# A change to a kernel

A Trainium2 kernel in Tile. Each change is traced through the code before it is run; then its result is given, and at the end why.

## The inputs

From the reference program:

~~~python
D_MODEL = 1024
BATCH = 1
SEQ = 256
DEPTH = 2
CTX_LEN = 256
GRID_W = 64
HEAD_DIM = 64
MIX_W = D_MODEL
A_HEADS = D_MODEL // (4 * HEAD_DIM)
A_DK = HEAD_DIM // 2
A_DV = HEAD_DIM
A_W = A_HEADS * HEAD_DIM
B_HEADS = 3 * D_MODEL // (8 * HEAD_DIM)
B_KV_HEADS = 2
B_W = B_HEADS * HEAD_DIM
B_KV_W = B_KV_HEADS * HEAD_DIM
C_HEADS = 3 * D_MODEL // (8 * HEAD_DIM)
C_W = C_HEADS * HEAD_DIM
WIN_H = 8
WIN_W = 16
Q_BLOCK = 128
ROPE_THETA = 10000.0
EPS = 1e-6
SPLIT_SIZES = (A_W, A_W, A_W, A_W, B_W, B_KV_W, B_KV_W, B_W, C_W, C_W, C_W, C_W)
IN_W = sum(SPLIT_SIZES)
N_MIXERS = 2
RMS_EPS = 1e-6
LN_EPS = 1e-5
GMLP_EXPAND = 2
GMLP_WIDTH = GMLP_EXPAND * D_MODEL
GMLP_CHUNK = 128
GMLP_GROUPS = 8
GMLP_GROUP_WIDTH = GMLP_WIDTH // GMLP_GROUPS
HEADS_PER_GROUP = D_MODEL // HEAD_DIM
DILATED_GROUPS = ((128, 1), (512, 4), (2048, 16))
N_DIL_GROUPS = len(DILATED_GROUPS)
ATTN_WIDTH = HEADS_PER_GROUP * HEAD_DIM
ATTN_BLOCK = 128
N_A_LAYERS = (DEPTH + 1) // 2
def setup_inputs(seed=0):
    out = dict(first_inputs(seed))
    for name, value in second_inputs(seed + 1).items():
        if name != "x":
            out[name + "_2"] = value
    return out
def setup_inputs(seed=0):
    import zlib
    import numpy as np
    out = dict(_drawn_inputs(seed))
    spreads = {}
    factors = {'norm_g': 4.282,
     'b_ada': 4.317,
     'diff_q_norm': 8.0,
     'diff_k_norm': 8.0,
     'lambda_q1': 5.256,
     'lambda_k1': 7.892,
     'lambda_q2': 8.0,
     'lambda_k2': 8.0,
     'diff_subln': 6.096,
     'gqa_q_norm': 8.0,
     'gqa_k_norm': 8.0,
     'nat_q_norm': 8.0,
     'nat_k_norm': 8.0,
     'nat_rpb': 8.0,
     'a_ln_b_2': 30.265,
     'norm_post_2': 4.885,
     'a_ln_g_2': 8.0,
     'a_b_s_2': 4.253}
    for name, (base, spread) in spreads.items():
        noise = np.random.default_rng([zlib.crc32(name.encode()), seed]).standard_normal(out[name].shape)
        drawn = base * np.exp(spread * noise) if base else spread * noise
        out[name] = jnp.asarray(drawn.astype(out[name].dtype))
    for name, factor in factors.items():
        out[name] = (out[name] * factor).astype(out[name].dtype)
    return out
~~~

## The kernel

This version passes the check below. Parts that the changes do not touch are left out, as marked.

~~~python
import math
from contextlib import ExitStack
import numpy as np
import concourse.bass as bass
import concourse.tile as tile
from concourse import mybir
from concourse.masks import make_identity
from concourse._compat import with_exitstack
F32 = mybir.dt.float32
F32R = mybir.dt.float32r
F16 = mybir.dt.float16
BF16 = mybir.dt.bfloat16
AF = mybir.ActivationFunctionType
ALU = mybir.AluOpType
AX = mybir.AxisListType
PSUM = bass.MemoryType.PSUM
P = 128
D = 1024
KC = D // P
EPS = 1e-6
LN_EPS = 1e-5
NEG = -1.0e30
BANKS = {"pj": 3, "sc": 2, "tr": 2}
NW, NRAW, NEARLY = 8, 3, 12
PSCALE = 2.0**14
PLAIN = ("", "", "", "")
HALF = ("", "g", "", "g")
MOST = ("g", "g", "", "g")
KINDS = ("A", "A", "B", "B", "C", "C", "C")
YCOL = (0, 128, 256, 448, 640, 768, 896)
class Line:
    def __init__(self):
        self.t = 0.0
        self.tasks = []
        self.free = {}
    def add(self, gen, delay=0.0, after=()):
        task = {"gen": gen, "at": self.t + delay, "delay": delay, "after": list(after), "done": None}
        self.tasks.append(task)
        return task
    def spend(self, us):
        self.t += us
    def at(self, task):
        if any(d["done"] is None for d in task["after"]):
            return None
        return max([task["at"]] + [d["done"] + task["delay"] for d in task["after"]])
    def step(self, task):
        try:
            d = next(task["gen"])
            task["after"] = []
            task["at"] = self.t + d
        except StopIteration:
            task["done"] = self.t
            self.tasks.remove(task)
    def poll(self):
        while True:
            for task in self.tasks:
                at = self.at(task)
                if at is not None and at <= self.t:
                    break
            else:
                return
            self.step(task)
    def finish(self, tasks):
        while [x for x in tasks if x["done"] is None]:
            at, _, task = min(
                (self.at(x), i, x) for i, x in enumerate(self.tasks) if self.at(x) is not None
            )
            self.t = max(self.t, at)
            self.step(task)
    def take(self, what, n, of):
        held = self.free.setdefault(what, [0.0] * of)
        held.sort()
        if held[n - 1] > self.t:
            return False
        held[:n] = [math.inf] * n
        return True
    def take_all(self, *wants):
        if any(sorted(self.free.setdefault(w, [0.0] * of))[n - 1] > self.t for w, n, of in wants):
            return False
        return all([self.take(*w) for w in wants])
    def give(self, what, n, later=0.0):
        held = self.free[what]
        for _ in range(n):
            held[held.index(math.inf)] = self.t + later
@with_exitstack
def tile_kernel(ctx, tc, a, out):
    nc = tc.nc
    per = ctx.enter_context(tc.tile_pool(name="per", bufs=1))
    wpool = ctx.enter_context(tc.tile_pool(name="wpool", bufs=1))
    sm = ctx.enter_context(tc.tile_pool(name="sm", bufs=1))
    hpool = ctx.enter_context(tc.tile_pool(name="hpool", bufs=1))
    scr = ctx.enter_context(tc.tile_pool(name="scr", bufs=1))
    psum = ctx.enter_context(tc.tile_pool(name="psum", bufs=1, space=PSUM))
    ident = per.tile([P, P], F32, name="ident")
    make_identity(nc, ident)
    mhalf = per.tile([P, 8], F32, name="mhalf")
    nc.gpsimd.memset(mhalf, -0.5)
    xs = per.tile([P, 2, D], F32, name="xs")
    ccol = per.tile([P, KC, 2], F32, name="ccol")
    gcols = per.tile([P, 2, KC], F32, name="gcols")
# ... lines 101 to 103 left out
    def urgent(n):
        def deco(f):
            def g(*p, **k):
                with tc.high_priority(n):
                    return f(*p, **k)
            return g
        return deco
    stage = [wpool, NRAW]
    def load_raw(src, q):
        pool, n = stage
        raw = pool.tile([P, 2, 512], F32, tag="raw", bufs=n, name="raw")
        w = src.shape[2]
        nk = 1024 // w
        flat = raw.rearrange("p k c -> p (k c)").rearrange("p (k c) -> p k c", c=w)
        nc.sync.dma_start(flat, src[:, nk * q : nk * q + nk, :])
        return raw
    def load_piece(src, q, how=""):
        w = src.shape[2]
        nk = 1024 // w
        flat = lambda t: t.rearrange("p k c -> p (k c)").rearrange("p (k c) -> p k c", c=w)
        raw = load_raw(src, q)
        hi = wpool.tile([P, 2, 512], F32R, tag="whi", bufs=NW, name="whi")
        lo = wpool.tile([P, 2, 512], F32R, tag="wlo", bufs=NW, name="wlo")
        if "v" in how:
            nc.vector.tensor_copy(hi, raw)
        else:
            nc.scalar.copy(hi, raw)
        if "g" in how:
            for j in range(2):
                nc.gpsimd.tensor_tensor(lo[:, j], raw[:, j], hi[:, j].bitcast(F32), ALU.subtract)
        else:
            nc.vector.tensor_tensor(lo, raw, hi.bitcast(F32), ALU.subtract)
        return [(flat(hi)[:, k], flat(lo)[:, k]) for k in range(nk)]
    def load_w(src, how=PLAIN):
        return [c for q in range(src.shape[2] // P) for c in load_piece(src, q, how[q])]
    def mm3(ps, act, tb, w, c0, c1, k0=0, first=True, last=True, ks=range(KC)):
        ahi, alo = act
        for k in ks:
# ... lines 142 to 151 left out
    def rstd_of(ss, n, scale, eps, tag):
        ms = sm.tile([P, 8], F32, tag=tag + "m", bufs=4, name="ms")
        nc.gpsimd.tensor_scalar(ms[:, :n], ss, scale, eps, ALU.mult, ALU.add)
        rs = sm.tile([P, 8], F32, tag=tag + "r", bufs=4, name="rs")
        nc.gpsimd.tensor_tensor(rs[:, :n], ms[:, :n], mhalf[:, :n], ALU.pow)
        return rs[:, :n]
    def s512(name):
        return scr.tile([P, 512], F32, tag="s512", bufs=3, name=name)
    def bank(tag, name, shape=(P, 512)):
        return psum.tile(list(shape), F32, tag=tag, bufs=BANKS[tag], name=name)
    po_bank = psum.tile([P, 2, 2, P], F32, name="po_bank")
    po_next = [0]
    def po_slot():
        po_next[0] ^= 1
        return po_bank[:, po_next[0]]
    def x_act():
        return tuple(hpool.tile([P, KC, 256], F32R, tag=f"hx{t}", name=f"hx{t}") for t in "hl")
    def row_rstd(x, vec=False):
        ss = sm.tile([P, 2], F32, tag="hss", bufs=4, name="hss")
        for hf in range(2):
            junk = scr.tile([P, 512], BF16, tag="sq", bufs=1, name="junk")
            xh = x[:, hf * 512 : (hf + 1) * 512]
            if vec:
                nc.vector.tensor_tensor_reduce(junk, xh, xh, 1.0, 0.0, ALU.mult, ALU.add, ss[:, hf : hf + 1])
            else:
                nc.scalar.activation(junk, xh, AF.Square, accum_out=ss[:, hf : hf + 1])
        sst = sm.tile([P, 1], F32, tag="hst", bufs=4, name="hst")
        nc.vector.tensor_tensor(sst, ss[:, 0:1], ss[:, 1:2], ALU.add)
        return rstd_of(sst, 1, 1.0 / D, EPS, "h")
# ... lines 181 to 184 left out
        ps = bank("tr", "hps", (P, 4, P))
# ... lines 186 to 198 left out
    def make_h_gain(tb, act, npre):
# ... lines 200 to 202 left out
        for hf in range(2):
# ... lines 204 to 212 left out
            nc.vector.tensor_tensor(lo[:, o, t], ps, hi[:, o, t].bitcast(F32), ALU.subtract)
    def row_halves(t, src):
        nc.sync.dma_start(t, src.partition_broadcast(P))
        return [t[:, hf * 512 : (hf + 1) * 512] for hf in range(2)]
    def y_to_act(c, tb, act, scale):
        hi, lo = act
        n = len(c)
        ps = bank("tr", "yps", (P, 4, P))
        for i, (src, _) in enumerate(c):
            nc.tensor.transpose(ps[:, i, :], src, ident)
        c0 = c[0][1]
        t = slice(tb * P, (tb + 1) * P)
        nc.scalar.mul(hi[:, c0 : c0 + n, t], ps[:, :n, :], scale)
        nc.vector.scalar_tensor_tensor(
            lo[:, c0 : c0 + n, t], ps[:, :n, :], scale, hi[:, c0 : c0 + n, t].bitcast(F32), ALU.mult, ALU.subtract
        )
    def split_v(dst, src, wk, eng=nc.vector):
        w = src.shape[-1]
        of = lambda t: t.rearrange("p (n m d) -> p n m d", m=dst.shape[2], d=64)
        v1, v2, v3 = (dst[:, :, :, i, :] for i in range(3))
        nc.scalar.copy(v1, of(src))
        r1 = of(wk.tile([P, 256], F32, tag="vr", bufs=1, name="vr")[:, :w])
        eng.tensor_tensor(r1, of(src), v1, ALU.subtract)
        nc.gpsimd.tensor_copy(v2, r1)
        nc.gpsimd.tensor_tensor(v3, r1, v2, ALU.subtract)
    @urgent(400)
    def softmax_t(pss, n, nm, sign, z, wk):
        nch = n // P
        pe = wk.tile([P, n], F32, tag="pe", bufs=2, name="pe")
        zs = [z] + [small(1, "zp", 4) for _ in pss[1:]]
        c = 0
        for ps, zz in zip(pss, zs):
# ... lines 245 to 249 left out
        pp = wk.tile([P, 2, n], F16, tag="pp", bufs=2, name="pp")
        nc.scalar.mul(pp[:, 0, :], pe, PSCALE)
        nc.vector.scalar_tensor_tensor(pp[:, 1, :], pe, PSCALE, pp[:, 0, :], ALU.mult, ALU.subtract)
        pt = wk.tile([P, 2, nch, P], F16, tag="pt", bufs=3, name="pt")
# ... lines 254 to 258 left out
    def scores(units):
        for i in range(3):
            for o, q, k in units:
                nc.tensor.matmul(o, q[i == 2], k[i == 1], start=(i == 0), stop=(i == 2))
    @urgent(80)
    def pv(ps, pt, vs):
        n = len(vs)
        for i, v in enumerate(vs):
            v = v.rearrange("p t d -> p (t d)")
            nc.tensor.matmul(ps, pt[:, 0, i, :], v[:, 0:128], start=(i == 0), stop=False)
            nc.tensor.matmul(ps[:, 64:128], pt[:, 0, i, :], v[:, 128:192], start=False, stop=False)
            nc.tensor.matmul(ps, pt[:, 1, i, :], v[:, 0:128], start=False, stop=(i == n - 1))
    def small(w, tag, bufs=4):
        return sm.tile([P, w], F32, tag=tag, bufs=bufs, name=tag)
    def first_block():
        with ExitStack() as st:
            pool = lambda name, **k: st.enter_context(tc.tile_pool(name=name, **k))
# ... lines 276 to 278 left out
            x1d = dr.tile([2, P, D], F32, name="x1d")
            def act_tiles(strm):
                if strm == "x":
                    return x_act()
                return tuple(hp.tile([P, KC, 256], F32R, tag=f"h{strm}{t}", name=f"h{strm}{t}") for t in "hl")
            H = {"x": act_tiles("x"), "c": act_tiles("c")}
            yc = [hp.tile([P, D], F32, name=f"yc{tb}") for tb in range(2)]
            ytok = [xs[:, 0, :], xs[:, 1, :], yc[0], yc[1]]
            consts = {}
            bcol = tb_.tile([P, 2, 3, KC], F32, name="bcol")
            nc.sync.dma_start(bcol, a["bcol"])
            nc.gpsimd.tensor_scalar(bcol[:, :, 1, :], bcol[:, :, 1, :], 1.0, None, ALU.add)
            th = tb_.tile([P, KC, 2], F32, name="cth")
            nc.scalar.activation(th, ccol, AF.Tanh, scale=0.5)
            csil = tb_.tile([P, KC, 2], F32, name="csil")
            nc.vector.scalar_tensor_tensor(csil, th, 1.0, ccol, ALU.add, ALU.mult)
            nc.vector.tensor_scalar(csil, csil, 0.5, None, ALU.mult)
            cst = tb_.tile([P, KC, 32], F32, name="cst")
            nc.vector.memset(cst, 0.0)
            nc.vector.tensor_copy(cst[:, :, 0:2], csil)
            sel = tb_.tile([P, 2], F32, name="sel")
            nc.vector.tensor_reduce(
                sel, ident.rearrange("p (a b) -> p b a", a=4)[:, 0:2, :], AX.X, ALU.add
            )
            mcol = [tb_.tile([P, 3, 2, KC], F32, name=f"mcol{l}") for l in range(2)]
            def ada(l, s):
                ps = bank("sc" if l == 0 and s < 4 else "pj", "adaps")
                for q in range(4):
                    raw = load_raw(a["w_ada"][l, s], q)
                    for k in (2 * q, 2 * q + 1):
                        r = slice(32 * (k % 4), 32 * (k % 4) + 32)
                        nc.tensor.matmul(
                            ps[r, :], cst[:, k, :], raw[:, k % 2, :], start=(k < 4), stop=(k >= 4)
                        )
                rows = s512("rows")
                nc.scalar.copy(rows, ps)
                cps = bank("tr", "cps", (P, 4, 2))
                for j in range(4):
                    nc.tensor.matmul(cps[:, j, :], rows[:, j * P : (j + 1) * P], sel, start=True, stop=True)
                k = slice(4 * (s % 2), 4 * (s % 2) + 4)
                o = mcol[l][:, s // 2, :, k].rearrange("p i k -> p k i")
                nc.vector.tensor_tensor(
                    o, cps, bcol[:, l, s // 2, k].unsqueeze(2).to_broadcast([P, 4, 2]), ALU.add
                )
                if s // 2 == 1:
                    nc.vector.tensor_tensor(
                        o, o, gcols[:, l, k].unsqueeze(2).to_broadcast([P, 4, 2]), ALU.mult
                    )
            def h_halves(l, blks, rstds, hfs):
                for hf in hfs:
                    for blk in blks:
                        act, i = (H["x"], 0) if blk < 2 else (H["c"], 1)
                        make_h_half(
                            ytok[blk], rstds[blk], hf, slice((blk % 2) * P, (blk % 2) * P + P), act,
                            mcol[l][:, 1, i, :], mcol[l][:, 0, i, :],
                        )
            def times_tab(eng, kd, out, x, tab, full=True):
                dd = 32 if kd == "A" else 64
                wq = 192 if kd == "B" else 128
                if full and kd != "B":
                    v = lambda t: t[:, 0:256].rearrange("p (a g d) -> p a g d", a=2, d=dd)
                    eng.tensor_tensor(
                        v(out), v(x), tab.unsqueeze(2).to_broadcast([P, 2, 128 // dd, dd]), ALU.mult
                    )
                    return
                for i, c0, c1 in ((0, 0, wq), (1, wq, 256)):
                    if i == 1 or full:
                        v = lambda t: t[:, c0:c1].rearrange("p (g d) -> p g d", d=dd)
                        eng.tensor_tensor(
                            v(out), v(x), tab[:, i : i + 1].to_broadcast([P, (c1 - c0) // dd, dd]), ALU.mult
                        )
            def slab_state(l, s, kd):
                vw = 64 if kd == "B" else 128
                qk = [wk.tile([P, 4, 2, P], F32R, tag="qk" + t, bufs=2, name="qk") for t in "hl"]
                qx = None
                if kd == "B":
                    qx2 = wk.tile([P, 2, 4, P], F32R, tag="aux", bufs=1, name="qx")
                    qx = [qx2[:, i] for i in range(2)]
                vt = wk.tile([P, 4, vw // 64, 3, 64], BF16, tag="vt", bufs=2, name="vt")
                bias = None
                if kd == "C":
                    bias = wk.tile([P, 2, 2, 256], F32, tag="aux", bufs=1, name="rpb")
                    for hh in range(2):
                        for tb in range(2):
                            nc.sync.dma_start(bias[:, hh, tb, :], a["rpb"][l, 2 * (s - 4) + hh, tb])
                return qk, qx, vt, bias, {}
            def project(l, s, kd, S, blk, w, tabs, gtab, subt):
# ... lines 366 to 377 left out
                pj = wk.tile([P, 512], F32, tag="ev", bufs=4, name="ev")
# ... lines 379 to 381 left out
                sq = scr.tile([P, 256], F32, tag="sq", bufs=1, name="sq")
# ... lines 383 to 388 left out
                if full:
                    tg = wk.tile([P, 192], F32, tag="tg", bufs=1, name="tg")
                    nc.scalar.activation(tg[:, :gw], pj[:, cg : cg + gw], AF.Tanh, scale=0.5)
                    gt_ = wk.tile([P, 192], F32, tag=f"gate{blk}", bufs=2 if blk < 2 else 1, name="gate")
                    nc.vector.scalar_tensor_tensor(
                        gt_[:, :gw], tg[:, :gw], 1.0, pj[:, cg : cg + gw], ALU.add, ALU.mult
                    )
                    if kd == "A":
                        nc.gpsimd.tensor_tensor(gt_[:, :gw], gt_[:, :gw], subt, ALU.mult)
                    gates[blk] = gt_
                split_v(vt[:, blk : blk + 1], pj[:, 256:cg], wk, nc.gpsimd)
                qn = pj
                qv = pj[:, c0:256].rearrange("p (g d) -> p g d", d=d)
                nc.vector.tensor_tensor(qv, qv, rs.unsqueeze(2).to_broadcast([P, ng, d]), ALU.mult)
                fin = wk.tile([P, 320], F32, tag="fin", bufs=2, name="fin")
                if strm == "x" and kd != "C":
                    t1 = wk.tile([P, 256], F32, tag="t1", bufs=1, name="t1")
                    t2 = wk.tile([P, 256], F32, tag="t2", bufs=1, name="t2")
                    times_tab(nc.vector, kd, t1, qn, tabs["cos", kd][:, tb])
                    times_tab(nc.gpsimd, kd, t2, qn, tabs["sin", kd][:, tb])
                    hv = lambda t, i: t[:, 0:256].rearrange(
                        "p (g two h) -> p g two h", two=2, h=d // 2
                    )[:, :, i, :]
                    for i in range(2):
                        nc.vector.tensor_tensor(hv(fin, i), hv(t1, i), hv(t2, 1 - i), ALU.add)
                else:
                    times_tab(nc.vector, kd, fin, qn, gtab[kd], full)
                if kd == "B":
                    nc.gpsimd.tensor_copy(fin[:, 256:320], fin[:, 192:256])
                wins = (0, 192, 128) if kd == "B" else (0, 128)
                tp = bank("tr", "tp", (P, 4, P))
# ... lines 420 to 429 left out
            def attend(l, s, kd, S, blk, lam):
# ... lines 431 to 443 left out
                for ip, pr in enumerate(prs):
# ... lines 445 to 474 left out
                    ov = wk.tile([P, 2, 64], F32, tag="ov", bufs=2, name="ov")
# ... lines 476 to 478 left out
                    if kd == "A":
# ... lines 480 to 482 left out
                        od = wk.tile([P, 64], F32, tag="od", bufs=2, name="od")
# ... lines 484 to 486 left out
                        oq = wk.tile([P, 64], F32, tag="oq", bufs=1, name="oq")
# ... lines 488 to 502 left out
            def h_all(l, blk):
                rs = {blk: row_rstd(ytok[blk])}
                h_halves(l, (blk,), rs, (0, 1))
            def y_out(ya, blk, cs_):
                yt = ytok[blk]
                y_to_act(
                    [(yt[:, c * P : (c + 1) * P], c) for c in cs_], blk % 2,
                    ya["x" if blk < 2 else "c"], 0.5 / PSCALE,
                )
            gd = [dr.tile([2, KC, P], F32, name=f"gd{l}") for l in range(2)]
            def gates_out(l):
                ps = bank("tr", "gps")
                nc.tensor.transpose(ps[0:16, 0:P], mcol[l][:, 2, :, :].rearrange("p i k -> p (i k)"), ident)
                g = s512("grow")[0:16, 0:P]
                nc.scalar.copy(g, ps[0:16, 0:P])
                nc.sync.dma_start(gd[l].rearrange("i k p -> (i k) p"), g)
            def gates_of(l, i):
                return row_halves(
                    scr.tile([P, D], F32, tag="rowb", bufs=1, name="gtb"), gd[l][i].rearrange("k p -> (k p)")
                )
            def residual(l, blk):
                if l == 0:
                    load_x((blk,))
                else:
                    nc.sync.dma_start(ytok[blk], x1d[blk])
            def out_proj(l, blk, ya, ws, gt):
                strm, tb = ("x", blk) if blk < 2 else ("c", blk - 2)
                for n in range(2):
                    c = slice(n * 512, (n + 1) * 512)
                    ps = bank("pj", "ops")
                    mm3(ps, ya[strm], tb, ws[n], 0, 512)
                    o = ytok[blk][:, c]
                    nc.vector.tensor_tensor(ps, ps, gt[n], ALU.mult)
                    nc.vector.tensor_tensor(o, o, ps, ALU.add)
                    if l == 0 and strm == "x":
                        nc.sync.dma_start(x1d[tb, :, c], o)
            def load_x(blks):
                for blk in blks:
                    src = a["x" if blk < 2 else "ctx"]
                    nc.sync.dma_start(ytok[blk], src[(blk % 2) * P : (blk % 2) * P + P, :])
            with tc.tile_pool(name="stage", bufs=1) as early:
                stage[:] = early, NEARLY
                ada(0, 2)
                load_x((2, 3))
                ada(0, 0)
                load_x((0, 1))
                rstds = {blk: row_rstd(ytok[blk], True) for blk in (2, 3, 0, 1)}
                h_halves(0, (2, 3, 0, 1), rstds, (0,))
                w0 = [c for q in range(2) for c in load_piece(a["w_in"][0, 0], q, "g" if q else "")]
                ada(0, 3)
                stage[:] = wpool, NRAW
                ada(0, 1)
                stage[:] = early, NEARLY
                h_halves(0, (2, 3, 0, 1), rstds, (1,))
                w0 += [c for q in range(2, 4) for c in load_piece(a["w_in"][0, 0], q, "g")]
                stage[:] = wpool, NRAW
            wk = pool("wk", bufs=1)
            for nm, w in (("cosA", 32), ("sinA", 32), ("cosB", 64), ("sinB", 64)):
                t = tb_.tile([P, 2, w], F32, name=nm)
                nc.sync.dma_start(t, a[nm])
                consts[nm] = t
            for l in range(2):
                gains = tb_.tile([P, 448], F32, tag="gains", name="gains")
                nc.sync.dma_start(gains, a["gains"][l].partition_broadcast(P))
                lamv = s512("lamv")[:, 0:128].rearrange("p (a d) -> p a d", a=4)
                nc.sync.dma_start(lamv, a["lams"][l].partition_broadcast(P))
                lam_init = 0.8 - 0.6 * math.exp(-0.3 * l)
                lp = tb_.tile([P, 2, 32], F32, tag="lp", name="lp")
                nc.vector.tensor_tensor(lp, lamv[:, 0:2, :], lamv[:, 2:4, :], ALU.mult)
                ld = tb_.tile([P, 2], F32, tag="ld", name="ld")
                nc.vector.tensor_reduce(ld, lp, AX.X, ALU.add)
                le = tb_.tile([P, 2], F32, tag="le", name="le")
                nc.scalar.activation(le, ld, AF.Exp)
                lam = tb_.tile([P, 1], F32, tag="lam", name="lam")
# ... lines 577 to 585 left out
                tabs = {}
                for kd, n, dd in (("A", 2, 32), ("B", 2, 64)):
                    for cn in ("cos", "sin"):
                        t = tb_.tile([P, 2, n, dd], F32, tag=cn + kd + "t", name=cn + kd + "t")
                        for tb in range(2):
                            nc.gpsimd.tensor_tensor(
                                t[:, tb],
                                consts[cn + kd][:, tb, :].unsqueeze(1).to_broadcast([P, n, dd]),
# ... lines 594 to 598 left out
                for s in range(7):
                    kd = KINDS[s]
                    w = w0 if l == 0 and s == 0 else load_w(a["w_in"][l, s], PLAIN if l else MOST)
                    S = slab_state(l, s, kd)
                    for blk in (2, 3):
                        project(l, s, kd, S, blk, w, tabs, gtab, subt)
                    if l == 0:
                        if s == 6:
# ... lines 607 to 616 left out
                    for blk in (0, 1):
                        project(l, s, kd, S, blk, w, tabs, gtab, subt)
                    if l == 0 and s < 6:
                        ada(1, s)
                    if l == 0 and s in (3, 4):
                        ada(0, s + 1)
                    if (l, s) in ((0, 4), (1, 0)):
                        gates_out(l)
# ... lines 625 to 627 left out
                if l == 0:
# ... lines 629 to 637 left out
                    gt = gates_of(l, 1)
                    for blk in (2, 3):
                        residual(l, blk)
                        out_proj(l, blk, ya, ws, gt)
                    gtx = gates_of(l, 0)
                    H["c"] = act_tiles("c")
# ... lines 644 to 653 left out
                else:
                    for blk in (0, 1):
                        y_out(ya, blk, (4, 5, 6))
                    gtx = gates_of(l, 0)
                    npre = row_halves(yc[0], a["npre"][0])
                    ws = [load_w(a["w_out"][l, n]) for n in range(2)]
                    hx = x_act()
# ... lines 661 to 667 left out
    def post_add(tb, parts, npost, dst=None):
        ssp = small(4, "pss", 2)
        ts = []
        for i, (ps, c) in enumerate(parts):
            w = ps.shape[-1]
            junk = scr.tile([P, 512], BF16, tag="sq", bufs=1, name="junk")
# ... lines 674 to 679 left out
        for t, (_, c) in zip(ts, parts):
            nc.vector.scalar_tensor_tensor(xs[:, tb, c], t, rs, xs[:, tb, c], ALU.mult, ALU.add)
            if dst is not None:
                nc.sync.dma_start(dst[tb * P : (tb + 1) * P, c], xs[:, tb, c])
    def row(t, src):
        nc.sync.dma_start(t, src.partition_broadcast(P))
        return t
    def gmlp(hx):
        with ExitStack() as st:
            pool = lambda name, **k: st.enter_context(tc.tile_pool(name=name, **k))
            wk = pool("gwk", bufs=1)
            gp = pool("gp", bufs=1)
            lng = gp.tile([P, 2048], F32, name="lng")
            nc.sync.dma_start(lng, a["ln_g"][0].partition_broadcast(P))
            lnb = gp.tile([P, 2048], F32, name="lnb")
            nc.sync.dma_start(lnb, a["ln_b"][0].partition_broadcast(P))
            bs = gp.tile([P, 8], F32, name="bs")
            nc.sync.dma_start(bs, a["b_s"])
            ws = gp.tile([P, 8, P], F32, name="ws")
# ... lines 699 to 704 left out
            vn = [gp.tile([P, 2048], F32, name=f"vn{tb}") for tb in range(2)]
            st6 = [gp.tile([P, 4, 6], F32, name=f"st6_{tb}") for tb in range(2)]
# ... lines 707 to 716 left out
            for tb in range(2):
                mv = sm.tile([P, 2], F32, tag="mv", bufs=2, name="mv")
# ... lines 719 to 725 left out
            ya = tuple(gp.tile([P, 16, 256], F32R, name=t) for t in ("yh", "yl"))
            for g in range(8):
                w = load_w(a["a_w_in"][4 + g])
                for tb in range(2):
# ... lines 730 to 735 left out
                    gu = wk.tile([P, 256], F32, tag="gu", bufs=2, name="gu")
                    nc.scalar.activation(gu, pj[:, 0:256], AF.Gelu)
                    tz = wk.tile([P, 256], F32, tag="tz", bufs=2, name="tz")
# ... lines 739 to 741 left out
                    y = wk.tile([P, 256], F32, tag="gy", bufs=2, name="gy")
                    nc.vector.tensor_tensor(y, gu, tz, ALU.mult)
                    y_to_act([(y[:, i * P : (i + 1) * P], 2 * g + i) for i in range(2)], tb, ya, 0.5)
            npost = row(gp.tile([P, D], F32, name="npost"), a["npost"][0])
# ... lines 746 to 752 left out
            for tb in range(2):
# ... lines 754 to 757 left out
                if tb == 0:
                    h2 = x_act()
                    npre = row_halves(gp.tile([P, D], F32, name="npre"), a["npre"][1])
                make_h_gain(tb, h2, npre)
            return h2
    def dilated(hx):
        with ExitStack() as st:
            pool = lambda name, **k: st.enter_context(tc.tile_pool(name=name, **k))
            wk = pool("dwk", bufs=1)
            dp = pool("dp", bufs=1)
            mask = dp.tile([P, 1152], F32, name="mask")
            nc.sync.dma_start(mask, a["dmask"])
            rope = {}
            for nm in ("cosD", "sinD"):
                rope[nm] = dp.tile([P, 2, 64], F32, name=nm)
                nc.sync.dma_start(rope[nm], a[nm])
            ya = tuple(dp.tile([P, KC, 256], F32R, name=t) for t in ("yh", "yl"))
            def proj(w, tb, n=512):
                pj = bank("pj", "pj")[:, :n]
                mm3(pj, hx, tb, w, 0, n)
                return pj
            def rotate(pj, w, tb):
                t2 = wk.tile([P, 512], F32, tag="t2", bufs=1, name="t2")[:, :w]
                fin = wk.tile([P, 512], F32, tag="fin", bufs=2, name="fin")[:, :w]
                v3 = lambda t: t.rearrange("p (g d) -> p g d", d=64)
                hv = lambda t, j: t.rearrange("p (g two h) -> p g two h", two=2, h=32)[:, :, j, :]
                tab = lambda nm: rope[nm][:, tb, :].unsqueeze(1).to_broadcast([P, w // 64, 64])
                for j in range(2):
                    st_ = rope["sinD"][:, tb, 32 * (1 - j) : 32 * (2 - j)].unsqueeze(1).to_broadcast([P, w // 64, 32])
                    nc.vector.tensor_tensor(hv(t2, j), hv(pj[:, :w], 1 - j), st_, ALU.mult)
                nc.vector.tensor_tensor(v3(fin), v3(pj[:, :w]), tab("cosD"), ALU.mult)
                nc.vector.tensor_tensor(fin, fin, t2, ALU.add)
                return fin
            def rotate_pe(fin, n, tb, qk, g0):
                tp = bank("tr", "tp", (P, 4, P))
                for i in range(n):
                    nc.tensor.transpose(tp[:, i, :], fin[:, i * P : (i + 1) * P], ident)
                line.spend(0.11 * n)
                hi, lo = (t[:, 2 * g0 : 2 * g0 + n, tb * P : (tb + 1) * P] for t in qk)
                nc.scalar.copy(hi, tp[:, :n, :])
                nc.vector.tensor_tensor(lo, tp[:, :n, :], hi.bitcast(F32), ALU.subtract)
                yield 1.6
            def attend(pr, tb, qk, v01, v2, gate, lead):
# ... lines 801 to 825 left out
                        ps, m = tiles[hh, ic], small(1, "nm")
# ... lines 827 to 877 left out
                yq = wk.tile([P, P], F32, tag="yq", bufs=2, name="yq")
                rz = small(2, "rz", 6)
                nc.vector.reciprocal(rz, z)
                ov = wk.tile([P, 2, 64], F32, tag="ov", bufs=2, name="ov")
# ... lines 882 to 892 left out
            def pair(pr, last):
                qk = [wk.tile([P, 6, 256], F32R, tag="qk" + t, bufs=2, name="qk") for t in "hl"]
                v01 = wk.tile([P, 2, 2, 2, 3, 64], BF16, tag="v01", bufs=2, name="v01")
                v2 = wk.tile([P, 2, 2, 3, 64], BF16, tag="v2", bufs=2, name="v2")
                turned, gates = {}, {}
                def qkv(i, tb):
                    pj = proj(ws[i], tb)
                    fin = rotate(pj, 512 if i == 0 else 256, tb)
                    if i == 1:
                        split_v(v01[:, :, tb], pj[:, 256:512], wk)
                    turned[i, tb] = line.add(rotate_pe(fin, 4 - 2 * i, tb, qk, 2 * i), 5.0)
                def vz(tb):
                    pj = proj(ws[2], tb, 256)
                    split_v(v2[:, tb : tb + 1], pj[:, :P], wk)
                    tg = wk.tile([P, P], F32, tag="tg", bufs=1, name="tg")
                    nc.scalar.activation(tg, pj[:, P:], AF.Tanh, scale=0.5)
                    gates[tb] = wk.tile([P, P], F32, tag=f"gate{tb}", bufs=2, name="gate")
# ... lines 910 to 927 left out
            npost = row(dp.tile([P, D], F32, name="npost"), a["npost"][1])
# ... lines 929 to 945 left out
    with tc.manual_schedule(engines={mybir.EngineType.PE}):
        dilated(hx)
def _slabs(w, c=512):
    k, n = w.shape
    return np.ascontiguousarray(w.reshape(k // P, P, n // c, c).transpose(2, 1, 0, 3))
def _first_columns():
    r = lambda o, n: list(range(o, o + n))
    cols = []
    for i in range(2):
        for o in (0, 256, 512, 768):
            cols += r(o + 128 * i, 128)
    for i in range(2):
        cols += r(1024 + 192 * i, 192) + r(1408 + 64 * i, 64) + r(1536 + 64 * i, 64) + r(1664 + 192 * i, 192)
    for i in range(3):
        for o in (2048, 2432, 2816, 3200):
            cols += r(o + 128 * i, 128)
    return np.array(cols)
def _axial(d):
    nf = d // 4
    inv = np.float32(10000.0) ** (-np.arange(nf, dtype=np.float32) / np.float32(nf))
    t = np.arange(256)
    row = (t // 64).astype(np.float32)
    col = (t % 64).astype(np.float32)
    ang = np.concatenate([row[:, None] * inv, col[:, None] * inv], axis=-1).astype(np.float32)
    return np.cos(ang), np.sin(ang)
def _tables(cos, sin, scale=1.0):
    f = lambda m: np.ascontiguousarray(m.reshape(2, P, -1).transpose(1, 0, 2).astype(np.float32))
    return f(np.concatenate([cos, cos], -1)), f(np.concatenate([sin, -sin], -1))
def _layout(inp):
    g = lambda n: np.asarray(inp[n])
    f32 = np.float32
    A = {}
    A["x"] = np.ascontiguousarray(g("x")[0])
    A["ctx"] = np.ascontiguousarray(g("ctx")[0])
    A["ccol"] = np.ascontiguousarray(np.stack([g("c")[0], g("c_ctx")], -1).reshape(KC, P, 2).transpose(1, 0, 2))
    A["gcols"] = np.ascontiguousarray(g("norm_g").reshape(2, KC, P).transpose(2, 0, 1))
    A["npre"] = np.ascontiguousarray(g("norm_pre_2"))
    A["w_ada"] = np.stack([_slabs(w) for w in g("w_ada")])
    A["bcol"] = np.ascontiguousarray(g("b_ada").reshape(2, 3, KC, P).transpose(3, 0, 1, 2))
    cols = _first_columns()
    A["w_in"] = np.stack([_slabs(w[:, cols]) for w in g("w_in")])
    A["w_out"] = np.stack([_slabs(w) for w in g("w_out")])
    gains = []
    for l in range(2):
        dq, dk, bq, bk = (g(n)[l] for n in ("diff_q_norm", "diff_k_norm", "gqa_q_norm", "gqa_k_norm"))
        nq, nk, sl = (g(n)[l] for n in ("nat_q_norm", "nat_k_norm", "diff_subln"))
        gains.append(
            np.concatenate([dq, dk, bq, bk, nq, nk, np.tile(sl, 2)])
# ... lines 994 to 1000 left out
    dr = r[None, :] - r[:, None] + 7
# ... lines 1002 to 1022 left out
        blk = lambda i, j: list(range(3072 * i + 1024 * j + 128 * p, 3072 * i + 1024 * j + 128 * p + 128))
# ... lines 1024 to 1043 left out
def kernel(**inputs):
# ... lines 1045 to 1047 left out
    A = _layout(inputs)
    arrays, aps = {}, {}
    for name, arr in A.items():
        arr = np.ascontiguousarray(arr)
        arrays[f"in_{name}"] = arr
        aps[name] = nc.dram_tensor(f"in_{name}", arr.shape, mybir.dt.from_np(arr.dtype), kind="ExternalInput").ap()
    out = nc.dram_tensor("out_x", (256, D), F32, kind="ExternalOutput").ap()
# ... lines 1055 to 1059 left out
~~~

## The check

Each version is built for the chip and then run in the instruction-level simulator with its race detector on. The run must end, and the outputs must be finite and agree with the reference within bounds. A version can fail by a data race, a semaphore race, a deadlock, NaN or inf, wrong values, a read of memory that it has not written, or a refusal by the build. The simulator fills memory that was never written with NaN and refuses most reads of bytes that still belong to an earlier tile. Tile gives a tile its slot at its first write; tiles of one tag take their slots in the order in which the code first writes them, while other ready work may be reordered; a deadlock over slots is found when the kernel is built.

## Change 1, to the kernel above

~~~diff
--- before.py
+++ after.py
@@ -22,6 +22,7 @@
 NEG = -1.0e30
 BANKS = {"pj": 3, "sc": 2, "tr": 2}
 NW, NRAW, NEARLY = 8, 3, 12
+MODPOOL = True
 PSCALE = 2.0**14
 PLAIN = ("", "", "", "")
 HALF = ("", "g", "", "g")
@@ -226,12 +227,12 @@
         nc.vector.scalar_tensor_tensor(
             lo[:, c0 : c0 + n, t], ps[:, :n, :], scale, hi[:, c0 : c0 + n, t].bitcast(F32), ALU.mult, ALU.subtract
         )
-    def split_v(dst, src, wk, eng=nc.vector):
+    def split_v(dst, src, wk, eng=nc.vector, vrw=256):
         w = src.shape[-1]
         of = lambda t: t.rearrange("p (n m d) -> p n m d", m=dst.shape[2], d=64)
         v1, v2, v3 = (dst[:, :, :, i, :] for i in range(3))
         nc.scalar.copy(v1, of(src))
-        r1 = of(wk.tile([P, 256], F32, tag="vr", bufs=1, name="vr")[:, :w])
+        r1 = of(wk.tile([P, vrw], F32, tag="vr", bufs=1, name="vr")[:, :w])
         eng.tensor_tensor(r1, of(src), v1, ALU.subtract)
         nc.gpsimd.tensor_copy(v2, r1)
         nc.gpsimd.tensor_tensor(v3, r1, v2, ALU.subtract)
@@ -284,7 +285,6 @@
             H = {"x": act_tiles("x"), "c": act_tiles("c")}
             yc = [hp.tile([P, D], F32, name=f"yc{tb}") for tb in range(2)]
             ytok = [xs[:, 0, :], xs[:, 1, :], yc[0], yc[1]]
-            consts = {}
             bcol = tb_.tile([P, 2, 3, KC], F32, name="bcol")
             nc.sync.dma_start(bcol, a["bcol"])
             nc.gpsimd.tensor_scalar(bcol[:, :, 1, :], bcol[:, :, 1, :], 1.0, None, ALU.add)
@@ -293,18 +293,12 @@
             csil = tb_.tile([P, KC, 2], F32, name="csil")
             nc.vector.scalar_tensor_tensor(csil, th, 1.0, ccol, ALU.add, ALU.mult)
             nc.vector.tensor_scalar(csil, csil, 0.5, None, ALU.mult)
-            cst = tb_.tile([P, KC, 32], F32, name="cst")
-            nc.vector.memset(cst, 0.0)
-            nc.vector.tensor_copy(cst[:, :, 0:2], csil)
-            sel = tb_.tile([P, 2], F32, name="sel")
-            nc.vector.tensor_reduce(
-                sel, ident.rearrange("p (a b) -> p b a", a=4)[:, 0:2, :], AX.X, ALU.add
-            )
+            crow = dr.tile([2, KC, P], F32, name="crow")
             mcol = [tb_.tile([P, 3, 2, KC], F32, name=f"mcol{l}") for l in range(2)]
-            def ada(l, s):
-                ps = bank("sc" if l == 0 and s < 4 else "pj", "adaps")
+            def ada(s, cst, sel):
+                ps = bank("sc", "adaps")
                 for q in range(4):
-                    raw = load_raw(a["w_ada"][l, s], q)
+                    raw = load_raw(a["w_ada"][s], q)
                     for k in (2 * q, 2 * q + 1):
                         r = slice(32 * (k % 4), 32 * (k % 4) + 32)
                         nc.tensor.matmul(
@@ -316,14 +310,39 @@
                 for j in range(4):
                     nc.tensor.matmul(cps[:, j, :], rows[:, j * P : (j + 1) * P], sel, start=True, stop=True)
                 k = slice(4 * (s % 2), 4 * (s % 2) + 4)
-                o = mcol[l][:, s // 2, :, k].rearrange("p i k -> p k i")
+                o = mcol[0][:, s // 2, :, k].rearrange("p i k -> p k i")
                 nc.vector.tensor_tensor(
-                    o, cps, bcol[:, l, s // 2, k].unsqueeze(2).to_broadcast([P, 4, 2]), ALU.add
+                    o, cps, bcol[:, 0, s // 2, k].unsqueeze(2).to_broadcast([P, 4, 2]), ALU.add
                 )
                 if s // 2 == 1:
                     nc.vector.tensor_tensor(
-                        o, o, gcols[:, l, k].unsqueeze(2).to_broadcast([P, 4, 2]), ALU.mult
+                        o, o, gcols[:, 0, k].unsqueeze(2).to_broadcast([P, 4, 2]), ALU.mult
                     )
+            def rowb():
+                return tb_.tile([P, 2, D], F32, tag="rowb", bufs=1, name="rowb")
+            def cond(n):
+                t = rowb()
+                for i in range(n):
+                    nc.sync.dma_start(t[:, i, :], crow[i].rearrange("k p -> (k p)").partition_broadcast(P))
+                return t
+            def modulate(l, f, cb, n):
+                i, k = f // KC, f % KC
+                raw = wpool.tile([P, 2, 512], F32, tag="raw", bufs=NRAW, name="raw").rearrange("p k c -> p (k c)")
+                nc.sync.dma_start(raw, a["w_mod"][KC * (3 * l - 2) + f])
+                o = mcol[l][:, i, 0:n, k]
+                junk = scr.tile([P, D], BF16, tag="s512", bufs=3, name="junk")
+                nc.vector.tensor_tensor_reduce(junk, raw, cb[:, 0, :], 1.0, 0.0, ALU.mult, ALU.add, o[:, 0:1])
+                if n == 2:
+                    if MODPOOL:
+                        nc.gpsimd.tensor_tensor(raw, raw, cb[:, 1, :], ALU.mult)
+                        nc.scalar.activation(raw, raw, AF.Identity, accum_out=o[:, 1:2])
+                    else:
+                        nc.vector.tensor_tensor_reduce(junk, raw, cb[:, 1, :], 1.0, 0.0, ALU.mult, ALU.add, o[:, 1:2])
+                b, g = bcol[:, l, i, k : k + 1], gcols[:, l, k : k + 1]
+                if i == 1:
+                    nc.vector.tensor_scalar(o, o, b, g, ALU.add, ALU.mult)
+                else:
+                    nc.vector.tensor_scalar(o, o, b, None, ALU.add)
             def h_halves(l, blks, rstds, hfs):
                 for hf in hfs:
                     for blk in blks:
@@ -396,21 +415,20 @@
                     if kd == "A":
                         nc.gpsimd.tensor_tensor(gt_[:, :gw], gt_[:, :gw], subt, ALU.mult)
                     gates[blk] = gt_
-                split_v(vt[:, blk : blk + 1], pj[:, 256:cg], wk, nc.gpsimd)
+                split_v(vt[:, blk : blk + 1], pj[:, 256:cg], wk, nc.gpsimd, P)
                 qn = pj
                 qv = pj[:, c0:256].rearrange("p (g d) -> p g d", d=d)
                 nc.vector.tensor_tensor(qv, qv, rs.unsqueeze(2).to_broadcast([P, ng, d]), ALU.mult)
                 fin = wk.tile([P, 320], F32, tag="fin", bufs=2, name="fin")
                 if strm == "x" and kd != "C":
-                    t1 = wk.tile([P, 256], F32, tag="t1", bufs=1, name="t1")
                     t2 = wk.tile([P, 256], F32, tag="t2", bufs=1, name="t2")
-                    times_tab(nc.vector, kd, t1, qn, tabs["cos", kd][:, tb])
+                    times_tab(nc.vector, kd, fin, qn, tabs["cos", kd][:, tb])
                     times_tab(nc.gpsimd, kd, t2, qn, tabs["sin", kd][:, tb])
                     hv = lambda t, i: t[:, 0:256].rearrange(
                         "p (g two h) -> p g two h", two=2, h=d // 2
                     )[:, :, i, :]
                     for i in range(2):
-                        nc.vector.tensor_tensor(hv(fin, i), hv(t1, i), hv(t2, 1 - i), ALU.add)
+                        nc.vector.tensor_tensor(hv(fin, i), hv(fin, i), hv(t2, 1 - i), ALU.add)
                 else:
                     times_tab(nc.vector, kd, fin, qn, gtab[kd], full)
                 if kd == "B":
@@ -516,10 +534,9 @@
                 g = s512("grow")[0:16, 0:P]
                 nc.scalar.copy(g, ps[0:16, 0:P])
                 nc.sync.dma_start(gd[l].rearrange("i k p -> (i k) p"), g)
-            def gates_of(l, i):
-                return row_halves(
-                    scr.tile([P, D], F32, tag="rowb", bufs=1, name="gtb"), gd[l][i].rearrange("k p -> (k p)")
-                )
+            def gates_of(l, n):
+                t = rowb()
+                return [row_halves(t[:, i, :], gd[l][i].rearrange("k p -> (k p)")) for i in range(n)]
             def residual(l, blk):
                 if l == 0:
                     load_x((blk,))
@@ -541,26 +558,41 @@
                     src = a["x" if blk < 2 else "ctx"]
                     nc.sync.dma_start(ytok[blk], src[(blk % 2) * P : (blk % 2) * P + P, :])
             with tc.tile_pool(name="stage", bufs=1) as early:
+                cst = early.tile([P, KC, 32], F32, name="cst")
+                nc.vector.memset(cst, 0.0)
+                nc.vector.tensor_copy(cst[:, :, 0:2], csil)
+                sel = early.tile([P, 2], F32, name="sel")
+                nc.vector.tensor_reduce(
+                    sel, ident.rearrange("p (a b) -> p b a", a=4)[:, 0:2, :], AX.X, ALU.add
+                )
                 stage[:] = early, NEARLY
-                ada(0, 2)
+                ada(2, cst, sel)
                 load_x((2, 3))
-                ada(0, 0)
+                ada(0, cst, sel)
                 load_x((0, 1))
                 rstds = {blk: row_rstd(ytok[blk], True) for blk in (2, 3, 0, 1)}
                 h_halves(0, (2, 3, 0, 1), rstds, (0,))
                 w0 = [c for q in range(2) for c in load_piece(a["w_in"][0, 0], q, "g" if q else "")]
-                ada(0, 3)
+                ada(3, cst, sel)
                 stage[:] = wpool, NRAW
-                ada(0, 1)
+                ada(1, cst, sel)
                 stage[:] = early, NEARLY
                 h_halves(0, (2, 3, 0, 1), rstds, (1,))
                 w0 += [c for q in range(2, 4) for c in load_piece(a["w_in"][0, 0], q, "g")]
                 stage[:] = wpool, NRAW
+                for i in range(2):
+                    nc.sync.dma_start(crow[i].rearrange("k p -> p k"), csil[:, :, i])
             wk = pool("wk", bufs=1)
-            for nm, w in (("cosA", 32), ("sinA", 32), ("cosB", 64), ("sinB", 64)):
-                t = tb_.tile([P, 2, w], F32, name=nm)
-                nc.sync.dma_start(t, a[nm])
-                consts[nm] = t
+            mods = [(0, 2 * KC + k) for k in range(KC)] + [(1, f) for f in range(3 * KC)]
+            cb = {}
+            def mod_next(l, s):
+                if (l, s) == (0, 0) or not mods:
+                    return
+                if l == 0 and mods[0] == (1, 2 * KC):
+                    return
+                if l not in cb:
+                    cb[l] = cond(2 - l)
+                modulate(*mods.pop(0), cb[l], 2 - l)
             for l in range(2):
                 gains = tb_.tile([P, 448], F32, tag="gains", name="gains")
                 nc.sync.dma_start(gains, a["gains"][l].partition_broadcast(P))
@@ -583,7 +615,11 @@
                     for kd, c0, c1 in (("A", 0, 64), ("B", 64, 192), ("C", 192, 320))
                 }
                 subt = gains[:, 320:448]
-                tabs = {}
+                tabs, consts = {}, {}
+                cs4 = s512("cs").rearrange("p (t a d) -> p t a d", t=4, a=2)
+                for i, (nm, w) in enumerate((("cosA", 32), ("sinA", 32), ("cosB", 64), ("sinB", 64))):
+                    consts[nm] = cs4[:, i, :, :w]
+                    nc.sync.dma_start(consts[nm], a[nm])
                 for kd, n, dd in (("A", 2, 32), ("B", 2, 64)):
                     for cn in ("cos", "sin"):
                         t = tb_.tile([P, 2, n, dd], F32, tag=cn + kd + "t", name=cn + kd + "t")
@@ -602,6 +638,7 @@
                     S = slab_state(l, s, kd)
                     for blk in (2, 3):
                         project(l, s, kd, S, blk, w, tabs, gtab, subt)
+                        mod_next(l, s)
                     if l == 0:
                         if s == 6:
                             ya["c"] = act_tiles("c")
@@ -616,11 +653,8 @@
                             y_out(ya, blk, (0, 1, 2, 3))
                     for blk in (0, 1):
                         project(l, s, kd, S, blk, w, tabs, gtab, subt)
-                    if l == 0 and s < 6:
-                        ada(1, s)
-                    if l == 0 and s in (3, 4):
-                        ada(0, s + 1)
-                    if (l, s) in ((0, 4), (1, 0)):
+                        mod_next(l, s)
+                    if (l, s) in ((0, 4), (1, 4)):
                         gates_out(l)
                     if s < 6:
                         for blk in (0, 1):
@@ -635,11 +669,10 @@
                     for blk in (0, 1):
                         attend(l, 6, "C", S, blk, lam)
                     ws = [load_w(a["w_out"][l, n]) for n in range(2)]
-                    gt = gates_of(l, 1)
+                    gtx, gt = gates_of(l, 2)
                     for blk in (2, 3):
                         residual(l, blk)
                         out_proj(l, blk, ya, ws, gt)
-                    gtx = gates_of(l, 0)
                     H["c"] = act_tiles("c")
                     for blk in (2, 3):
                         h_all(1, blk)
@@ -654,7 +687,7 @@
                 else:
                     for blk in (0, 1):
                         y_out(ya, blk, (4, 5, 6))
-                    gtx = gates_of(l, 0)
+                    (gtx,) = gates_of(l, 1)
                     npre = row_halves(yc[0], a["npre"][0])
                     ws = [load_w(a["w_out"][l, n]) for n in range(2)]
                     hx = x_act()
@@ -980,7 +1013,9 @@
     A["ccol"] = np.ascontiguousarray(np.stack([g("c")[0], g("c_ctx")], -1).reshape(KC, P, 2).transpose(1, 0, 2))
     A["gcols"] = np.ascontiguousarray(g("norm_g").reshape(2, KC, P).transpose(2, 0, 1))
     A["npre"] = np.ascontiguousarray(g("norm_pre_2"))
-    A["w_ada"] = np.stack([_slabs(w) for w in g("w_ada")])
+    A["w_ada"] = _slabs(g("w_ada")[0][:, : 2 * D])
+    rest = np.concatenate([g("w_ada")[0][:, 2 * D :], g("w_ada")[1]], 1)
+    A["w_mod"] = np.ascontiguousarray(rest.T.reshape(4 * KC, P, D))
     A["bcol"] = np.ascontiguousarray(g("b_ada").reshape(2, 3, KC, P).transpose(3, 0, 1, 2))
     cols = _first_columns()
     A["w_in"] = np.stack([_slabs(w[:, cols]) for w in g("w_in")])
~~~

### Trace

1. Hunks in order, with what each touches.
- `MODPOOL = True`: a constant.
- `split_v`: new width `vrw=256` for tag `vr`; the `project` caller passes `P`.
- `consts`: the early dict goes. `cst` and `sel` move from `tb_` to `early`. DRAM tile `crow` [2, KC, P] is new.
- `ada(s, cst, sel)`: layer 0 only, `adaps` on PSUM tag `sc` only, `a["w_ada"][s]`.
- New `rowb`, `cond`, `modulate`: tag `rowb` [P, 2, D] in `tb_`, tag `raw` in `wpool`, a BF16 `junk` on tag `s512`, columns of `mcol`.
- `project`: `t1` goes; `fin` takes the cosine product in place.
- `gates_of(l, n)`: reads `gd[l][i]` for i < n into `rowb`.
- `mods`, `cb`, `mod_next`: the schedule of 32 modulation pieces.
- `cs4` on tag `s512` holds the tables, per layer.
- Main loop: `mod_next` after each `project`; the `ada(1, s)` calls go; `gates_out` moves to (0, 4) and (1, 4).
- `_layout`: `w_ada` cut to 2D columns; `w_mod` added.

2. `split_v` width. In `project` the source is `pj[:, 256:cg]`, 64 or 128 columns as `slab_state`'s `vw` gives, so `[:, :w]` of a 128-wide tile is whole. The dilated callers keep 256: `pj[:, 256:512]` and `pj[:, :P]`. Closed.

3. Host layout of `w_mod`. `rest` is 1024 x (1024 + 3072), so `rest.T.reshape(32, 128, 1024)` has piece j holding output columns 128j to 128j+127, one per partition. The index `KC * (3 * l - 2) + f` gives, for (0, 16), -16+16 = 0; for (0, 23), 7; for (1, 0), 8; for (1, 23), 31. First, middle and last all match. `_slabs` of 1024 x 2048 gives four slabs, and `ada` is called with s = 2, 0, 3, 1.

4. `crow`. Is it written before `cond` reads it? Both rows are stored inside the early block from `csil[:, :, i]`, and `cond` first runs at (0, 1). Feature order `(k p)` agrees with `ccol`'s `reshape(KC, P, 2)`. DRAM order comes from Tile's tracked dependency on the tile, as with `gd`. Sound.

5. Schedule by hand. `mods` has 8 + 24 = 32 entries. At (0, 0) `mod_next` returns. Layer 0 makes 4 calls per s for s = 1..6, so 24 calls: s = 1 and 2 consume (0, 16..23), s = 3..6 consume (1, 0..15). The next head is (1, 16), equal to `(1, 2 * KC)`. Layer 1 at s = 0 and 1 consumes (1, 16..23), then `not mods` returns. `gates_out(0)` at s = 4 follows the last (0, 23) at s = 2. `h_all(1, blk)` at the end of layer 0 needs `mcol[1]` rows 0 and 1, done at s = 6 on block 1. Those counts are exact.

6. How many streams does each piece write? The call is `modulate(*mods.pop(0), cb[l], 2 - l)`. In layer 0, n = 2, so `o = mcol[l][:, i, 0:n, k]` covers both streams: column 0 by the vector reduce, column 1 by `nc.scalar.activation(raw, raw, AF.Identity, accum_out=o[:, 1:2])`. In layer 1, n = 1, and the pieces are (1, 16..23), that is i = 2, k = 0..7. Only `mcol[1][:, 2, 0, k]` is written. Who writes `mcol[1][:, 2, 1, :]`? Formerly `ada(1, 4)` and `ada(1, 5)` wrote it, since `o` ran over both streams; both calls are removed. `ada` now addresses `mcol[0]` alone. No printed line fills those 8 columns.

7. Does anything read them? `gates_out(1)` at (1, 4) runs the unchanged line `nc.tensor.transpose(ps[0:16, 0:P], mcol[l][:, 2, :, :].rearrange("p i k -> p (i k)"), ident)`. That operand is 16 columns: 0..7 written, 8..15 are stream 1 and unwritten. Is the result dead? The Trainium skill's tensor-engine page gives a transpose as `in.T @ identity`, so unwritten columns land in rows 8..15 of the bank and leave rows 0..7 alone. `nc.scalar.copy(g, ps[0:16, 0:P])` and the DMA to all of `gd[1]` carry them on, while `gates_of(1, 1)` reads only `gd[1][0]`. The output would therefore not be spoiled, yet the read itself happens, on NaN fill, on every schedule. `mcol1` has one tag and one slot in `tb_`, so no earlier layer's data fills it.

8. Space, in bytes per partition. Added: `rowb` 2·1024·4 = 8192. Removed: scr `rowb` 4096, `cst` 1024 (now in `early`), tables 2·(32+32+64+64)·4 = 1536, `t1` 1024, `vr` 512; total 8192. With `wk` open the sum is unchanged, and `sel` also leaves. With `early` open, growth is 8192 - 4096 - 1536 = 2560, on a stage of 12·4096 bytes; `wk` is larger than that stage, since `qk`, `ev`, `aux`, `vt`, `pe`, `pp`, `pt` and the gates alone pass 50 KiB. No refusal follows.

9. Slots of `rowb`, bufs = 1. The layer 0 `cond` tile is last read at (0, 6); then `gates_of(0, 2)` takes the slot, then `cond(1)` at (1, 0), then `gates_of(1, 1)`. The readers of `gtx` in layer 0 stand partly in omitted lines 644 to 653, inside the `l == 0` branch, ahead of `cond(1)` in the code. No cycle shows.

10. `junk` of [P, 1024] BF16 is 2048 bytes, the size of an `s512` slot. `cs4` is 4·2·64 = 512 floats; `cs4[:, i, :, :w]` is filled by DMA at exactly the width that `consts[cn + kd][:, tb, :]` reads back, so the unfilled tail of A tables is not read.

11. Engines. GpSimd multiplies `raw` by `cb[:, 1, :]`, both SBUF; ScalarE sums it. The vector reduce reads `raw` before GpSimd overwrites it, an order Tile's semaphores keep. The scalars `b` and `g` are [P, 1] F32. `(o + b) * g` equals the old pair of ops. `fin` in place: each half adds `hv(t2, 1 - i)` onto itself, elementwise, so no half is read after being changed.

12. Weighing. Values, schedule, space and slots hold up. The only fault found is step 7, which is certain: `gates_out(1)` transposes eight columns of `mcol[1]` that the n = 1 path leaves unwritten. The values stay out of the output, but the check counts reading unwritten memory as a failure, and the copy would put NaN on the way. The forecast is an unwritten read, with NaN as its other possible label.

Verdict before the run: it reads memory that it has not written, or goes out of bounds (chance of passing: 10 in 100).

### Result

The version produced NaN or inf.

~~~text
NonfiniteError: gps_7326 has 1024 nan elements, 50%
~~~

## Trying a fix

Step 7 found this. `gps_7326` is the bank of `gates_out(1)`: 16 rows by 128 columns are 2048 elements, and rows 8 to 15 hold 8 · 128 = 1024, the reported 50%. The repair must limit transpose, copy and store to the `2 - l` streams that `modulate` writes.

~~~diff
--- before.py
+++ after.py
@@ -531,8 +531,10 @@
             def gates_out(l):
                 ps = bank("tr", "gps")
-                nc.tensor.transpose(ps[0:16, 0:P], mcol[l][:, 2, :, :].rearrange("p i k -> p (i k)"), ident)
-                g = s512("grow")[0:16, 0:P]
-                nc.scalar.copy(g, ps[0:16, 0:P])
-                nc.sync.dma_start(gd[l].rearrange("i k p -> (i k) p"), g)
+                n = 2 - l
+                m = n * KC
+                nc.tensor.transpose(ps[0:m, 0:P], mcol[l][:, 2, 0:n, :].rearrange("p i k -> p (i k)"), ident)
+                g = s512("grow")[0:m, 0:P]
+                nc.scalar.copy(g, ps[0:m, 0:P])
+                nc.sync.dma_start(gd[l][0:n].rearrange("i k p -> (i k) p"), g)
             def gates_of(l, n):
                 t = rowb()
~~~

Layer 0 keeps all 16 rows. Layer 1 transposes the 8 written columns into rows 0 to 7 and stores `gd[1][0]`, all that `gates_of(1, 1)` reads. No slot, byte or instruction is added. The remaining risk is a later fault that the NaN hid, for instance around the single `rowb` slot or in left-out lines; the recounted schedule and space show none, so passing is likely. Chance of passing: 88 in 100.

The patched version passed the check.

The pass confirms that the narrowed transpose, copy and store let the rest of the change hold; the patched version was not run on a chip. The patch cures the fault, since the unwritten columns are no longer read, and adds no wait. It gives up no part of the change. `gd[1][1]` now stays unwritten, so a later reader of it would need its own source. The narrowed lines were not tested apart.

## Why change 1 failed

The deciding rule is the check's own: memory that was never written holds NaN, and NaN carried from it into a tile that is then read, here the bank `gps_7326`, counts as a failure whether or not the result is used.

The transpose line also stands in the passing kernel. There `ada(1, 4)` and `ada(1, 5)` wrote both streams before the (1, 0) call of `gates_out`, which protected it.

On a chip (not run), only the checker objects: the stray values stay in rows 8 to 15 and reach `gd[1][1]`, which no printed line reads, since `gates_of(l, 1)` takes index 0 alone.

The trace in hindsight. The cause was reached exactly. The reported kind, NaN in the transpose's output, is the one step 12 kept as its second label; the unwritten read it put first is the origin, but the simulator let it run and stopped on the result.

Steps 6 and 7 decided it, and both hold.

Step 8's size for `wk` leans on widths in left-out lines, and step 9's slot order on the left-out end of layer 0. The pass of the patched version bears out what they conclude, no refusal over space and no cycle over slots, as it keeps those lines. The trace named no second fault, and the run showed none.

To carry over. When a change narrows the writer of a tile to fewer streams or columns, recheck every unchanged reader of that tile for slices that still span the old extent, even if the extra results are never used.
